# A change to a kernel

A Trainium2 kernel in Tile. Each change is traced through the code before it is run; then its result is given, and at the end why.

## The inputs

From the reference program:

~~~python
D_MODEL = 1024
BATCH = 1
SEQ = 1024
DEPTH = 1
N_MEM = 256
A_HEADS = 4
A_HEAD_DIM = 64
A_V_DIM = 2 * A_HEAD_DIM
B_GROUPS = ((128, 1), (512, 4), (2048, 16))
B_HEADS_PER_GROUP = 4
B_HEAD_DIM = 128
C_HEADS = 4
C_HEAD_DIM = 128
N_BRANCHES = 3
BRANCH_WIDTH = 512
D_FF = -(-8 * D_MODEL // (3 * 256)) * 256
Q_BLOCK = 128
EPS = 1e-6
ALIBI_MAX_BIAS = 8.0
A_QK_COLS = A_HEADS * 2 * A_HEAD_DIM
A_V_COLS = A_HEADS * A_V_DIM
B_COLS = len(B_GROUPS) * B_HEADS_PER_GROUP * B_HEAD_DIM
C_Q_COLS = C_HEADS * C_HEAD_DIM
IN_SIZES = (A_QK_COLS, A_QK_COLS, A_V_COLS, B_COLS, B_COLS, B_COLS, C_Q_COLS)
D_IN = sum(IN_SIZES)
kernel_name = 'gated_hybrid_diff_dilated_memory_block'
_drawn_inputs = setup_inputs
def setup_inputs(seed: int = 0) -> dict:
    key = jax.random.key(seed)
    ks = jax.random.split(key, 32)
    L = DEPTH
    def nrm(k, shape, fan_in):
        return jax.random.normal(k, shape, jnp.float32) * fan_in ** -0.5
    def gain(k, shape):
        return 1.0 + 0.02 * jax.random.normal(k, shape, jnp.float32)
    def small(k, shape, scale):
        return scale * jax.random.normal(k, shape, jnp.float32)
    return {
        'x': jax.random.normal(ks[0], (BATCH, SEQ, D_MODEL), jnp.float32),
        'mem': jax.random.normal(ks[1], (BATCH, N_MEM, D_MODEL), jnp.float32),
        'norm_mix': gain(ks[2], (L, D_MODEL)),
        'w_in': nrm(ks[3], (L, D_MODEL, D_IN), D_MODEL),
        'w_gate': nrm(ks[4], (L, D_MODEL, N_BRANCHES * D_MODEL), D_MODEL),
        'b_gate': small(ks[5], (L, N_BRANCHES * D_MODEL), 0.02),
        'a_q_norm': gain(ks[6], (L, A_HEAD_DIM)),
        'a_k_norm': gain(ks[7], (L, A_HEAD_DIM)),
        'a_lambda_q1': small(ks[8], (L, A_HEAD_DIM), 0.1),
        'a_lambda_k1': small(ks[9], (L, A_HEAD_DIM), 0.1),
        'a_lambda_q2': small(ks[10], (L, A_HEAD_DIM), 0.1),
        'a_lambda_k2': small(ks[11], (L, A_HEAD_DIM), 0.1),
        'a_subln': gain(ks[12], (L, A_V_DIM)),
        'b_q_norm': gain(ks[13], (L, B_HEAD_DIM)),
        'b_k_norm': gain(ks[14], (L, B_HEAD_DIM)),
        'mem_norm': gain(ks[15], (L, D_MODEL)),
        'w_mem_kv': nrm(ks[16], (L, D_MODEL, 2 * C_HEADS * C_HEAD_DIM), D_MODEL),
        'c_q_norm': gain(ks[17], (L, C_HEAD_DIM)),
        'c_k_norm': gain(ks[18], (L, C_HEAD_DIM)),
        'w_branch': nrm(ks[19], (L, N_BRANCHES, BRANCH_WIDTH, D_MODEL), BRANCH_WIDTH),
        'w_out': nrm(ks[20], (L, D_MODEL, D_MODEL), D_MODEL),
        'norm_ffn': gain(ks[21], (L, D_MODEL)),
        'w_ffn_gate': nrm(ks[22], (L, D_MODEL, D_FF), D_MODEL),
        'w_ffn_up': nrm(ks[23], (L, D_MODEL, D_FF), D_MODEL),
        'w_ffn_down': nrm(ks[24], (L, D_FF, D_MODEL), D_FF),
    }
def setup_inputs(seed=0):
    import zlib
    import numpy as np
    out = dict(_drawn_inputs(seed))
    spreads = {}
    factors = {'norm_mix': 3.427,
     'b_gate': 8.0,
     'a_q_norm': 6.006,
     'a_k_norm': 6.427,
     'a_lambda_k1': 8.0,
     'a_lambda_q2': 8.0,
     'a_subln': 6.875,
     'b_q_norm': 8.0,
     'b_k_norm': 8.0,
     'mem_norm': 8.0,
     'c_q_norm': 8.0,
     'c_k_norm': 8.0,
     'norm_ffn': 3.985}
    for name, (base, spread) in spreads.items():
        noise = np.random.default_rng([zlib.crc32(name.encode()), seed]).standard_normal(out[name].shape)
        drawn = base * np.exp(spread * noise) if base else spread * noise
        out[name] = __import__('jax').numpy.asarray(drawn.astype(out[name].dtype))
    for name, factor in factors.items():
        out[name] = (out[name] * factor).astype(out[name].dtype)
    return out
~~~

## The kernel

This version passes the check below. Parts that the changes do not touch are left out, as marked.

~~~python
import math
from functools import partial
from contextlib import ExitStack
import concourse.bass as bass
import concourse.tile as tile
from concourse import mybir
from concourse.masks import make_identity
from concourse._compat import with_exitstack
F32 = mybir.dt.float32
F32R = mybir.dt.float32r
F16 = mybir.dt.float16
I32 = mybir.dt.int32
AF = mybir.ActivationFunctionType
ALU = mybir.AluOpType
AX = mybir.AxisListType
PSUM = bass.MemoryType.PSUM
DRAM = bass.MemoryType.DRAM
P = 128
D = 1024
T = 1024
KT = D // P
NMEM = 256
AH = 4
BH = 4
DFF = 2816
NF = DFF // P
EPS = 1e-6
LAMBDA_INIT = 0.8 - 0.6
BIG = 1e30
A4 = 20
EV_BUFS = {"g": 5, "s": 4, "c": 2, "ws": 2}
EARLY = 3
NG = 12
C_FIRST, C_STEP, A_FIRST, A_STEP, B_FIRST, B_STEP = 2, 0.375, 18, 1.0, 52, 1.64
C_LAG, A_LAG, B_LAG, END_LAG = 1, 0, 8, 2
A_AHEAD = (0, 1, 1, 1, 1, 1, 0, 0)
JOBS_AHEAD = 2
X_ADD = "10011000 00000000"
X_LOW = "00110001 11101110"
KV_LOW = "1110 0000 0111 1011"
T_LOW = "1101 0101 0101 0101"
GATE_ADD = "11011"
T_ORDER = (("T1", (0, 1, 2, 3)), ("T3", (0, 1, 2)), ("T4", (0, 1, 2, 3)), ("T3", (3,)))
SLOPE_A = [2.0 ** (-8.0 * (i + 1) / AH) for i in range(AH)]
SLOPE_B = [2.0 ** (-8.0 * (i + 1) / 12) for i in range(12)]
UNITS = ([(h, 4 + h) for h in range(4)] + [(8, 9), (10, 11)] + [(12 + n, 24 + n) for n in range(12)]
         + [(36 + h, 40 + h) for h in range(4)] + [(44, 45), (46, 47)])
U_AQK, U_AV, U_BQK, U_BV = 0, 4, 6, 18
PK_NMIX, PK_NMEM, PK_NFFN, PK_BG = 0, 8, 16, 24
PK_AQ, PK_AK, PK_SUB, PK_BQ, PK_BK, PK_CQ, PK_CK = range(48, 55)
PK_LAM = 56
PK_COLS = PK_LAM + 4 * 64
@with_exitstack
def hybrid_block_kernel(ctx: ExitStack, tc: tile.TileContext, xT, memT, w_ab, w_cq, w_kv,
                        w_gate, w_br, w_out, w_fg, w_fu, w_fd, pk_d, strip_d, bias0_d, bias1_d, bias2_d, out):
    nc = tc.nc
    def pool(name, bufs=1, space=None, stack=ctx):
        kw = {} if space is None else {"space": space}
        if space is not DRAM:
            kw["reuse_waits"] = "tile"
        return stack.enter_context(tc.tile_pool(name=name, bufs=bufs, **kw))
    def rsqrt(tp, val, n, shape, names, bufs=None):
        z, t = (tp.tile(shape, F32, name=m, bufs=bufs) for m in names)
        nc.scalar.activation(t, val, AF.Ln, bias=cst[:, {64: 0, 128: 1, D: 3, 0: 4}[n]:][:, :1])
        nc.scalar.activation(z, t, AF.Exp, bias=cst[:, 2:3], scale=-0.5)
        nc.vector.tensor_mul(t, z, z)
        nc.vector.scalar_tensor_tensor(out=t, in0=val, scalar=n * EPS, in1=t, op0=ALU.add, op1=ALU.mult)
        nc.vector.scalar_tensor_tensor(out=z, in0=t, scalar=1.5, in1=z, op0=ALU.subtract, op1=ALU.mult, reverse0=True)
        return z
    nc.scalar.preload_act_table_set("natural_log_exp_and_others")
    dram = pool("dram", space=DRAM)
    V, G = nc.vector, nc.gpsimd
    spill = [dram.tile([P, 4, T], F32, name=f"spill{b}") for b in range(3)]
    const = pool("const")
    ident = const.tile([P, P], F32, name="ident")
    make_identity(nc, ident)
    pk = const.tile([P, PK_COLS], F32, name="pk")
    nc.sync.dma_start(out=pk, in_=pk_d)
    cst = const.tile([P, 5], F32, name="cst")
    for i, v in enumerate((64 * EPS, 128 * EPS, -0.5 * math.log(2.0), D * EPS, 0.0)):
        nc.vector.memset(cst[:, i:i + 1], v)
    ones = const.tile([P, P], F32, name="ones")
    nc.vector.memset(ones, 1.0)
    gk = const.tile([P, 8], F32, name="gk")
# ... lines 85 to 91 left out
    gx, gf = (const.tile([P, KT], F32, name=f"g{m}") for m in "xf")
    for g, col in ((gx, PK_NMIX), (gf, PK_NFFN)):
        nc.vector.tensor_scalar(out=g, in0=pk[:, col:col + KT], scalar1=(2.0 * D) ** 0.5, scalar2=None, op0=ALU.mult)
    lams = const.tile([P, 4], F32, name="lams")
    nlam = lams[:, 3:4]
    wp = pool("wp")
    mmp = pool("mmp", 2, PSUM)
    in_turn = tc.keep_in_program_order
    def load_pieces(src, nk, cols, engs=((nc.scalar.copy, nc.gpsimd),), then=None):
        kp = 512 // cols
        pieces = []
        for k0 in range(0, nk, 2 * kp):
            kn = min(2 * kp, nk - k0)
            raw = wp.tile([P, 1024], F32, name="raw", bufs=3)[:, :kn * cols]
            dma = nc.sync.dma_start(out=raw.rearrange("p (a b) -> p a b", b=cols), in_=src[:, k0:k0 + kn])
            if then:
                in_turn(dma)
                then.pop()()
            for k1 in range(0, kn, kp):
                w = min(kp, kn - k1) * cols
                r = raw[:, k1 * cols:k1 * cols + w]
                wh = wp.tile([P, 512], F32R, name="wh", bufs=8)[:, :w]
                wl = wp.tile([P, 512], F32R, name="wl", bufs=8)[:, :w]
                hi, lo = engs[len(pieces) % len(engs)]
                hi(wh, r)
                lo.tensor_sub(wl, r, wh.bitcast(F32))
                pieces.append((wh, wl))
        def at(k):
            i = (k % kp) * cols
            return [t[:, i:i + cols] for t in pieces[k // kp]]
        return at
    big = pool("big", 16)
    hT = [[big.tile([P, 2, 512], F32R, name="t4") for _ in range(KT)] for _ in range(2)]
    att = ctx.enter_context(ExitStack())
    banks = ExitStack()
    def bank_pools():
        return pool("spp", 3, PSUM, banks), pool("tpp", 2, PSUM, banks), pool("opp", 1, PSUM, banks)
    spp, tpp, opp = bank_pools()
    small = pool("small", 3, stack=att)
    def ps_tile(pl, name):
        return pl.tile([P, 512], F32, name=name)
    def project(lhs, pair, w):
        ps = ps_tile(mmp, "mm").rearrange("p (a b) -> p a b", a=2)
        for i in range(2):
            cols = slice((2 * pair + i) * P, (2 * pair + i + 1) * P)
            for kt in range(KT):
                wh, wl = w(kt)
                aH, aL = (lhs[kt][:, s, cols] for s in range(2))
                nc.tensor.matmul(ps[:, i], lhsT=aH, rhs=wh, start=kt == 0, stop=False)
                nc.tensor.matmul(ps[:, i], lhsT=aH, rhs=wl, start=False, stop=False)
                nc.tensor.matmul(ps[:, i], lhsT=aL, rhs=wh, start=False, stop=kt == KT - 1)
        return ps
    strict = [False]
    def pe(ins):
        return in_turn(ins) if strict[0] else ins
    def matmul(out_, l, r, start=True, stop=True):
        return pe(nc.tensor.matmul(out_, lhsT=l, rhs=r, start=start, stop=stop))
    def transpose(out_, in_):
        return pe(nc.tensor.transpose(out=out_, in_=in_, identity=ident))
    def accumulate(ps, w, r, start, stop):
        (wh, wl), (rh, rl) = w, r
        matmul(ps, wh, rh, start, False)
        matmul(ps, wh, rl, False, False)
        matmul(ps, wl, rh, False, stop)
    def product(ps, w, nk, rhs):
        for k in range(nk):
            accumulate(ps, w(k), rhs(k), k == 0, k == nk - 1)
        return ps
    low = [G]
    def half_products(bank, src, rs, nk):
        n = nk * P
        ps = bank()
        wh = wp.tile([P, 512], F32R, name="wh", bufs=8)[:, :n]
        wl = wp.tile([P, 512], F32R, name="wl", bufs=8)[:, :n]
        nc.scalar.copy(wh, src)
        low[0].tensor_sub(wl, src, wh.bitcast(F32))
        return product(ps, lambda k: [t[:, k * P:(k + 1) * P] for t in (wh, wl)], nk, lambda k: [rs[k][:, i] for i in range(2)])
    def halves(srcs, i, nk):
        raw = wp.tile([P, 1024], F32, name="raw", bufs=3)[:, :2 * nk * P].rearrange("p (a b) -> p a b", a=2)
        srcs(i, raw)
        return raw[:, 0], raw[:, 1]
    def first_block(bank, srcs, rs, nk, u2, c11):
        a11, a12 = halves(srcs, 0, nk)
        nc.scalar.copy(u2, half_products(bank, a11, rs["11"], nk))
        nc.vector.tensor_add(c11, half_products(bank, a12, rs["21"], nk), u2)
    def quad(bank, srcs, rs, nk, outs, sums, u2=None):
        (a11, a12), (a21, a22) = (halves(srcs, i, nk) for i in range(2))
        def prod(src, op):
            return half_products(bank, src, rs[op], nk)
# ... lines 181 to 188 left out
        nc.vector.tensor_sub(s2, a22, a11)
        nc.vector.tensor_add(u2, prod(s2, "T2"), u2)
        nc.vector.tensor_sub(a12, a12, s2)
        nc.vector.tensor_add(u3, prod(a11, "T3"), u2)
        nc.vector.tensor_add(a21, a21, a22)
        nc.vector.tensor_sub(c21, u3, prod(a22, "T4"))
        yield 1, 0, c21
        pc = prod(a21, "T1")
        nc.vector.tensor_add(u3, pc, u3)
        yield 1, 1, u3
# ... lines 199 to 201 left out
    def split(dst, src, eng):
        nc.scalar.copy(dst[:, 0], src)
        eng.tensor_sub(dst[:, 1], src, dst[:, 0].bitcast(F32))
    def pieces(w):
        return lambda i, dst: nc.sync.dma_start(out=dst.rearrange("p a (k m) -> p (a k) m", m=P), in_=w[i])
    def norm_rows(nat, n, width, eng=nc.gpsimd):
        nat = nat[:, :n]
        seg = 256 // width
        ss = small.tile([P, 16], F32, name="ss")[:, :n * seg]
        for i in range(0, n, 2):
            sq = natp.tile([P, 2, 256], F32, name="sq", bufs=1)
            nc.scalar.activation(sq, nat[:, i:i + 2], AF.Square)
            nc.vector.reduce_sum(ss[:, i * seg:(i + 2) * seg], sq.rearrange("p a (s b) -> p (a s) b", b=width), axis=AX.X)
        rs = rsqrt(small, ss, width, [P, n * seg], [f"n{n * seg}{m}" for m in "zw"])
        v = nat.rearrange("p a (s b) -> p (a s) b", b=width)
        eng.tensor_mul(v, v, rs[:, :, None].broadcast_to([P, n * seg, width]))
    def rows(n):
        return natp.tile([P, 4, 256], F32, name="nat")[:, :n]
    def store(d, c, nat):
        nc.sync.dma_start(out=d[c], in_=nat)
    def load_rows(pl, d, c):
        nat = pl.tile([P, 4, 256], F32, name="nat", bufs=2)
        nc.sync.dma_start(out=nat, in_=d[c])
        return nat
    def transposes(blocks):
        tp = ps_tile(tpp, "tp")
        for i, b in enumerate(blocks):
            transpose(tp[:, i * P:(i + 1) * P], b)
        return tp
    proj = [dram.tile([2, P, 4, 256], F32, name=f"proj{u}") for u in range(len(UNITS))]
    proj_c = [dram.tile([2, P, 4, 256], F32, name=f"projc{u}") for u in range(2)]
    hopd = {(x, k): dram.tile([P, 2, 512], F32, name=f"hop{x}{k}") for x in ("T1", "T3", "T4") for k in range(4)}
    ckd, cvd = (dram.tile([P, 1024], F32, name=f"c{x}d") for x in "kv")
    vd = [dram.tile([16, 64, P], F32, name=f"vd{h}") for h in range(BH)]
    kst = att.enter_context(ExitStack())
    natp = pool("natp", 5, stack=kst)
    kvp = pool("kvp", stack=kst)
    ckT = kvp.tile([P, 4, NMEM], F32, name="ckT")
    cV = kvp.tile([P, 2, 512], F32, name="cV")
# ... lines 241 to 247 left out
    with ExitStack() as pst:
        tq = pool("tq", 12, stack=pst)
        mT = []
        for k in range(KT // 2):
            t = tq.tile([P, 2, 512], F32R, name="t4")
            mT += [t[:, :, :NMEM], t[:, :, NMEM:]]
        st = pst.enter_context(ExitStack())
        xp = pool("xp", stack=st)
        XE, XL, KVE = ([[(V, G)[int(c)] for c in w] for w in p.split()] for p in (X_ADD, X_LOW, KV_LOW))
        def gained(dst, src, col):
            g = pk[:, col:col + 1]
            nc.scalar.activation(dst[:, 0], src, AF.Copy, scale=g)
            nc.vector.scalar_tensor_tensor(out=dst[:, 1], in0=src, scalar=g, in1=dst[:, 0].bitcast(F32),
                                           op0=ALU.mult, op1=ALU.subtract)
        def load_x(c):
            xs = [xp.tile([P, 2, 512], F32, name="xn", bufs=4) if i < 2 else tq.tile([P, 2, 512], F32, name="t4")
                  for i in range(4)]
            for i, t in enumerate(xs):
                in_turn(nc.sync.dma_start(out=t, in_=xT[i * 2 * P:(i + 1) * 2 * P, c * 512:(c + 1) * 512].rearrange("(a p) t -> p a t", p=P)))
            return [xs[k // 2][:, k % 2] for k in range(KT)]
        def scaled(c, xs):
            acc = xp.tile([P, 512], F32, name="xa")
            for k, x in enumerate(xs):
                sq = xp.tile([P, 512], F32, name="xs", bufs=3) if k else acc
# ... lines 272 to 281 left out
        def load_mem(i):
            in_turn(nc.sync.dma_start(out=ms[i], in_=memT[i * 4 * P:(i + 1) * 4 * P].rearrange("(a p) t -> p a t", p=P)))
            for k in range(4 * i, 4 * i + 4):
                gained(mT[k], ms[i][:, k % 4], PK_NMEM + k)
        load_mem(0)
        w0 = load_pieces(w_kv[0], KT, 256, [(nc.vector.tensor_copy, e) for e in KVE[0]], [partial(load_mem, 1), lambda: None])
        def mem_kv(u):
            ps = project(mT, 0, load_pieces(w_kv[u], KT, 256, [(nc.vector.tensor_copy, e) for e in KVE[u]]) if u else w0)
            dst = rows(2) if u < 2 else cV[:, :, (u - 2) * 256:(u - 1) * 256]
            for i in range(2):
                nc.scalar.activation(dst[:, i], ps[:, i], AF.Copy, scale=rm[:, i:i + 1])
            return dst
# ... lines 294 to 306 left out
        hs = [load_x(0)]
        ck.append(mem_kv(1))
        scaled(0, hs[0])
        hs.append(load_x(1))
        scaled(1, hs[1])
        hops = {"11": hT[0][:4], "21": hT[0][4:], "22": hT[1][4:], "T1": [], "T2": [], "T3": [], "T4": []}
        def hop(name, pl, ks=range(4)):
            for k in ks:
                x = diffs[name][k]
                t = pl.tile([P, 2, 512], F32R, name="t4")
                split(t, x, (V, G)[int(T_LOW.split()[int(name[1]) - 1][k])])
                hops[name].append(t)
        for u in range(2):
            norm_rows(ck[u], 2, 128, nc.vector)
# ... lines 321 to 326 left out
        for c in range(2):
# ... lines 328 to 333 left out
            if c == 0:
                diffs = {f"T{i}": [] for i in range(1, 5)}
                for k in range(4):
# ... lines 337 to 342 left out
                    V.tensor_sub(b22, t2s[:, k % 2], b21)
                    for x, t in (("T1", b11), ("T3", b12), ("T2", t2s[:, k % 2]), ("T4", b22)):
                        diffs[x].append(t)
                for x, ks in T_ORDER:
                    hop(x, tq, ks)
        hop("T2", big)
        st.close()
        lp = pool("lp", stack=pst)
        turn = [0]
        def bank1():
            turn[0] += 1
            pl, name = ((mmp, "mm"), (spp, "sp"), (spp, "sp"), (mmp, "mm"), (spp, "sp"), (opp, "op"))[turn[0] % 6]
            return ps_tile(pl, name)
        def project2(u):
            raws = []
            for i in range(4):
                pl, name = ((wp, "raw"), (lp, "rawp"))[i % 2]
                r = pl.tile([P, 1024], F32, name=name, bufs=3)
                nc.sync.dma_start(out=r.rearrange("p (a b) -> p a b", b=256),
                                  in_=w_ab[u + i // 2][:, 4 * (i % 2):4 * (i % 2) + 4])
                raws.append(r)
            a11, a12, a21, a22 = raws
            def put(src):
                ps = []
                for k in range(2):
                    wh = wp.tile([P, 512], F32R, name="wh", bufs=8)
                    wl = wp.tile([P, 512], F32R, name="wl", bufs=8)
                    r = src[:, k * 512:(k + 1) * 512]
                    nc.scalar.copy(wh, r)
                    nc.gpsimd.tensor_sub(wl, r, wh.bitcast(F32))
                    ps.append((wh, wl))
                return lambda k: [t[:, (k % 2) * 256:(k % 2 + 1) * 256] for t in ps[k // 2]]
            def prod(w, op):
                for j in range(2):
                    ps = bank1().rearrange("p (a b) -> p a b", a=2)
                    for i in range(2):
                        cols = slice((2 * j + i) * P, (2 * j + i + 1) * P)
                        for k in range(4):
                            wh, wl = w(k)
                            aH, aL = (hops[op][k][:, s, cols] for s in range(2))
                            nc.tensor.matmul(ps[:, i], lhsT=aH, rhs=wh, start=k == 0, stop=False)
                            nc.tensor.matmul(ps[:, i], lhsT=aH, rhs=wl, start=False, stop=False)
                            nc.tensor.matmul(ps[:, i], lhsT=aL, rhs=wh, start=False, stop=k == 3)
                    yield slice(2 * j, 2 * j + 2), ps
            s1, s2 = (lp.tile([P, 1024], F32, name="ws", bufs=3) for _ in range(2))
            us = [wp.tile([P, 2, 256], F32, name="eg", bufs=3) if i % 4 else lp.tile([P, 2, 256], F32, name="pu")
# ... lines 389 to 400 left out
            nc.vector.tensor_sub(s2, a12, s2)
            for j, ps in prod(w, "T2"):
                nc.vector.tensor_add(us[j.start // 2], ps, us[j.start // 2])
            c21 = rows(4)
            for j, ps in prod(put(a11), "T3"):
                nc.vector.tensor_add(c21[:, j], ps, us[j.start // 2])
            c12, c22 = rows(4), rows(4)
# ... lines 408 to 434 left out
    strip = ap.tile([P, 27 * 64], F16, name="strip")
    def load_queries_keys(h):
        return [load_rows(ap, proj[U_AQK + h], c) for c in range(2)]
    gates = [dram.tile([P, T], F32, name=f"gate{n}") for n in range(3 * KT)]
    gatep = [[dram.tile([P, 512], F32, name=f"gatep{q}{i}") for i in range(2)] for q in range(NG)]
    def left(src):
        wh = wp.tile([P, 512], F32R, name="wh", bufs=8)
        wl = wp.tile([P, 512], F32R, name="wl", bufs=8)
        nc.scalar.copy(wh, src)
        nc.gpsimd.tensor_sub(wl, src, wh.bitcast(F32))
        return lambda k: [t[:, k * P:(k + 1) * P] for t in (wh, wl)]
    def block(w, rhs):
        ps = bank_f()
        for k in range(4):
            if k:
                yield
            accumulate(ps, w(k), rhs(k), k == 0, k == 3)
        return ps
    def hop_block(w, op):
        return block(w, lambda k: [hops[op][k][:, i] for i in range(2)])
    def gate_ab(q):
        a, u = {}, []
        def prep_11():
            (a[11], a[12]), (a[21], a[22]) = (halves(pieces((w_gate[q], w_gate[q + NG])), i, 4) for i in range(2))
            gate_engs[0].tensor_add(a[21], a[21], a[22])
            gate_engs[1].tensor_sub(a[22], a[21], a[11])
            return left(a[11])
        def run_11(w):
            u.append(early_sum())
            nc.scalar.copy(u[0], (yield from hop_block(w, "11")))
        def run_21(w):
            c11 = early_sum()
            nc.vector.tensor_add(c11, (yield from hop_block(w, "21")), u[0])
            nc.sync.dma_start(out=gates[q][:, :512], in_=c11)
        def prep_t2():
            gate_engs[2].tensor_sub(a[12], a[12], a[22])
            return left(a[22])
        def run_t2(w):
            nc.vector.tensor_add(u[0], (yield from hop_block(w, "T2")), u[0])
            nc.sync.dma_start(out=gatep[q][0], in_=u[0])
        def run_22(w):
            c12 = early_sum()
            nc.vector.tensor_add(c12, (yield from hop_block(w, "22")), u[0])
            nc.sync.dma_start(out=gatep[q][1], in_=c12)
        return ((prep_11, run_11), (lambda: left(a[12]), run_21), (prep_t2, run_t2), (lambda: left(a[12]), run_22))
    def gate_cd(q):
        a, c = {}, {}
        def prep_t3():
            raw = wp.tile([P, 1024], F32, name="raw", bufs=3)
            a[11], c["u"] = raw[:, :512], raw[:, 512:]
            nc.sync.dma_start(out=a[11].rearrange("p (k m) -> p k m", m=P), in_=w_gate[q][:, :4])
            nc.sync.dma_start(out=c["u"], in_=gatep[q][0])
            a[21], a[22] = halves(pieces((w_gate[q], w_gate[q + NG])), 1, 4)
            gate_engs[3].tensor_sub(a[11], a[11], a[21])
            return left(a[11])
        def run_t3(w):
            c[12], c[22] = early_sum(), early_sum()
            nc.sync.dma_start(out=c[12], in_=gatep[q][1])
            nc.vector.tensor_add(c["u"], (yield from hop_block(w, "T3")), c["u"])
        def prep_t1():
            gate_engs[4].tensor_add(a[21], a[21], a[22])
            return left(a[21])
        def run_t1(w):
            ps = yield from hop_block(w, "T1")
            nc.vector.tensor_add(c[22], ps, c["u"])
            nc.vector.tensor_add(c[12], ps, c[12])
            nc.sync.dma_start(out=gates[q + NG][:, 512:], in_=c[22])
            nc.sync.dma_start(out=gates[q][:, 512:], in_=c[12])
        def run_t4(w):
            nc.vector.tensor_sub(c["u"], c["u"], (yield from hop_block(w, "T4")))
            nc.sync.dma_start(out=gates[q + NG][:, :512], in_=c["u"])
# ... lines 506 to 508 left out
    def early_sum():
        return wp.tile([P, 512], F32, name="eg", bufs=3)
    def reload(x):
        hops[x] = [big.tile([P, 2, 512], F32R, name="t4") for _ in range(4)]
        for k in range(4):
            nc.sync.dma_start(out=hops[x][k].bitcast(F32), in_=hopd[x, k])
    def jobs():
        for q in range(NG - 2):
            yield from gate_ab(q)
        two = [gate_ab(q) for q in range(NG - 2, NG)]
        yield from two[0][:2]
        yield from two[1][:2]
        yield lambda: [reload(x) for x in ("T3", "T1")], None
        yield from two[0][2:]
        yield from two[1][2:]
        yield lambda: reload("T4"), None
        for q in range(NG):
            yield from gate_cd(q)
    def blocks_in_turn(todo):
        ready = []
        def more(n):
            while len(ready) < n:
                job = next(todo, None)
                if job is None:
                    return
                got = job[0]()
                if job[1]:
                    ready.append((got, job[1]))
# ... lines 537 to 546 left out
    def some_blocks(share):
        while fill and done[0] < share:
            if next(fill[0], fill) is fill:
                fill.pop(0)
            else:
                done[0] += 1
    def some_gates(share, step=None, lag=0):
        if step is not None:
            steps.append(step)
        with ExitStack() as s_:
            if len(steps) > lag:
                s_.enter_context(tc.issue_after(steps[-1 - lag].ins))
            some_blocks(4 * share)
    with ExitStack() as st:
        cp = pool("cp", stack=st)
        ckT = cp.tile([P, 4, NMEM], F32, name="ckT")
        nc.sync.dma_start(out=ckT.rearrange("p a b -> p (a b)"), in_=ckd)
        cV = cp.tile([P, 2, 512], F32, name="cV")
# ... lines 565 to 568 left out
        for u in range(2):
            qT = [cp.tile([P, T], F32, name="cqT", bufs=4) for _ in range(2)]
# ... lines 571 to 575 left out
            for hh in range(2):
                h = 2 * u + hh
                for c in range(2):
                    pT = cp.tile([P, 2, 512], F32, name="cpT", bufs=2)
                    for i in range(4):
# ... lines 581 to 583 left out
                        nm = small.tile([P, 2], F32, name="cnm")
                        nc.vector.tensor_reduce(out=nm[:, 0:1], in_=sp, op=ALU.min, axis=AX.X)
                        pr = cp.tile([P, NMEM], F32, name="cpr", bufs=3)
                        nc.scalar.activation(pr, sp, AF.Exp, bias=nm[:, 0:1], scale=-1.0, accum_out=nm[:, 1:2])
                        rl = small.tile([P, 1], F32, name="crl")
# ... lines 589 to 595 left out
                    oc = cp.tile([P, 512], F32, name="oc", bufs=2)
# ... lines 597 to 600 left out
    with ExitStack() as st:
        aq = pool("aq", stack=st)
        spa = pool("spa", 2, PSUM, st)
        tpp = pool("tpa", 1, PSUM, st)
        opp = pool("opa", 1, PSUM, st)
        def load_values(h):
            v = ap.tile([P, 4, 256], F32, name="nat", bufs=2).rearrange("p a b -> p (a b)").rearrange("p (k e) -> p k e", k=KT)
            for r2 in range(2):
                for s0 in range(2):
                    vs = proj[U_AV + h // 2].rearrange("c p (a b) e -> p c a b e", a=2)[64 * s0:64 * s0 + 64, :, r2, :,
                                                                                      (h % 2) * P:(h % 2 + 1) * P]
                    vd_ = v[64 * r2:64 * r2 + 64].rearrange("p (b t c) e -> p c t b e", b=2, t=2)[:, :, s0]
                    for r1 in range(2):
                        nc.sync.dma_start(out=vd_[:, r1], in_=vs[:, r1])
            return v
        def split_values(v):
            vH = ap.tile([P, KT, P], F32R, name="vH")
            vL = ap.tile([P, KT, P], F32R, name="vL")
            nc.scalar.copy(vH, v)
            nc.gpsimd.tensor_sub(vL, v, vH.bitcast(F32))
            return vH, vL
        own = (slice(0, 64), slice(64, P))
        def queries_keys(h, nats):
            QS = [aq.tile([P, T], F32R, name="qs", bufs=4) for c in range(2)]
            KA = [aq.tile([P, T], F32R, name="ka", bufs=4) for c in range(2)]
            KB = [aq.tile([P, T], F32R, name="kb", bufs=4) for c in range(2)]
# ... lines 627 to 649 left out
        def scores(qk, h, n, m, lc):
            QS, KA, KB = qk
            off = (11 - (8 * (n % 2) + n // 2)) * 64
            sp = spa.tile([P, T], F32, name="sp")
# ... lines 654 to 657 left out
            tt = aq.tile([P, T], F32, name="s4", bufs=4)
            nm = small.tile([P, 1], F32, name="anm")
# ... lines 660 to 663 left out
        def difference(pr, lc):
            rl = small.tile([P, 1], F32, name="arl")
            nc.vector.reciprocal(rl, lc[:, 1:2])
            nc.vector.scalar_tensor_tensor(out=rl, in0=lc[:, 0:1], scalar=nlam, in1=rl, op0=ALU.mult, op1=ALU.mult)
            nc.vector.scalar_tensor_tensor(out=pr[0], in0=pr[1], scalar=rl, in1=pr[0], op0=ALU.mult, op1=ALU.add)
        def turned(pr, pts, e):
            tp = spa.tile([P, T], F32, name="sp")
            for k in range(KT):
                transpose(tp[:, k * P:(k + 1) * P], pr[0][:, k * P:(k + 1) * P])
            tv = tp.rearrange("p (a b) -> p a b", a=KT)
            hi, lo = (t[:, :, e * P:(e + 1) * P] for t in pts)
            nc.scalar.copy(hi, tv)
            nc.vector.tensor_sub(lo, tv, hi.bitcast(F32))
        def outputs(h, pair, pts, lcs, v):
# ... lines 678 to 687 left out
            u_ = ap.tile([P, 256], F32, name="au")
            sq = ap.tile([P, 256], F32, name="asq")
# ... lines 690 to 695 left out
            vs_ = small.tile([P, 2], F32, name="avs")
# ... lines 697 to 706 left out
        def blocks(n):
            some_blocks(done[0] + n)
# ... lines 709 to 717 left out
        def score(i, m):
            if i < len(todo):
                h, n = todo[i]
                if i % 2 == 0 and m == 0:
                    sums_of[i // 2] = small.tile([P, 2, 2], F32, name="alc", bufs=4)
                tt, last = scores(qks[h], h, n, m, sums_of[i // 2][:, i % 2])
                exps[i, m] = tt
                if m:
                    steps.append(last)
        score(0, 0)
        score(0, 1)
        some_blocks(4 * A_FIRST)
        for i, (h, n) in enumerate(todo):
            if n == 0 and h < AH - 1:
                ahead = queries_keys(h + 1, load_queries_keys(h + 1))
            if i % 2 == 0:
                pts = [aq.tile([P, KT, 256], F32R, name=f"pt{x}") for x in "HL"]
            pr = [exps.pop((i, m)) for m in range(2)]
            difference(pr, sums_of[i // 2][:, i % 2])
            score(i + 1, 0)
            blocks(2 if n % 2 else 1)
            if n % 2 == 0:
                next(behind, None)
            score(i + 1, 1)
            if n % 2 == 0:
                next(behind, None)
            else:
                blocks(1)
            turned(pr, pts, n % 2)
# ... lines 747 to 763 left out
    with ExitStack() as st:
        up = pool("up", stack=st)
        bp = pool("bp", stack=st)
        bias0 = bp.tile([P, 256], F32, name="bias0")
        bias1 = bp.tile([P, 512], F32, name="bias1")
        bias2 = bp.tile([P, 128], F32, name="bias2")
        for t, s in ((bias0, bias0_d), (bias1, bias1_d), (bias2, bias2_d)):
            nc.sync.dma_start(out=t, in_=s)
        biases = (bias0, bias1, bias2)
        mix, oT = [], {}
        def fetch_out(b):
            for k in range(4):
                for c in range(2):
                    oT[b, k, c] = big.tile([P, 2, 512], F32R, name="t4")
                    t = bp.tile([P, 512], F32, name="oa", bufs=2)
                    nc.sync.dma_start(out=t, in_=spill[b][:, k, c * 512:(c + 1) * 512])
                    split(oT[b, k, c], t, nc.gpsimd)
        def branch_a():
            yield lambda: fetch_out(0), None
            def run(d, c):
                def products_(w):
                    if c == 0:
                        mix.append(big.tile([P, 2, 512], F32, name="t4"))
                    nc.scalar.copy(mix[d][:, c], (yield from block(w, lambda k: [oT[0, k, c][:, i] for i in range(2)])))
                return products_
            for d in range(KT):
                ws = []
                def prep(d=d, ws=ws):
                    ws.append(load_pieces(w_br[d], 4, P))
                    return ws[0]
                yield prep, run(d, 0)
                yield lambda ws=ws: ws[0], run(d, 1)
            yield lambda: fetch_out(2), None
        fill.append(blocks_in_turn(branch_a()))
        some_gates(B_FIRST, lag=0)
        def operands(h, g):
            slope = SLOPE_B[4 * g + h]
            bw = (256, 512, 128)[g]
            bias = bp.tile([P, 512], F32, name="bias", bufs=2)[:, :bw]
            nc.gpsimd.tensor_scalar(out=bias, in0=biases[g], scalar1=slope, scalar2=None, op0=ALU.mult)
            qT = bp.tile([P, T], F32, name="bqT", bufs=2)
            kT = bp.tile([P, T], F32, name="bkT", bufs=2)
            for c in range(2):
# ... lines 807 to 809 left out
                if g == 0:
                    nc.scalar.copy(qT.rearrange("p (n r j) -> p r n j", n=8, r=16)[:, 8 * c:8 * c + 8],
                                   tp.rearrange("p (r n j) -> p r n j", r=8, n=8))
                else:
                    nc.scalar.copy(qT[:, cs], tp)
                tp = transposes([nat[:, i, P:2 * P] for i in range(4)])
                nc.scalar.activation(kT[:, cs], tp, AF.Copy, scale=gk[:, 1:2])
            if g == 0:
                vt = bp.tile([P, 9, P], F32, name="vc", bufs=2)
# ... lines 819 to 822 left out
            else:
                vt = bp.tile([P, KT, P], F32, name="bvt", bufs=2)
                vu, vi = (U_BV + h, 1) if g == 1 else (U_BV + 4 + h // 2, h % 2)
                for c in range(2):
                    nc.sync.dma_start(out=vt[:, 4 * c:4 * c + 4], in_=proj[vu][c][:, :, vi * P:(vi + 1) * P])
# ... lines 828 to 830 left out
        for h in range(BH):
            st_mc = bp.tile([P, 3, 2, 8], F32, name="mc", bufs=2)
            U = []
            for g in range(3):
# ... lines 835 to 837 left out
                u_ = up.tile([P, T], F32, name=f"u{g}", bufs=2)
                U.append(u_)
                nms, ls = st_mc[:, g, 0], st_mc[:, g, 1]
                if g == 0:
                    kv_ = kT.rearrange("p (r j) -> p r j", r=16)
                    b0 = bias.rearrange("p (r j) -> p r j", r=16)
                    for q4 in range(2):
                        op = ps_tile(opp, "op")
                        for i in range(4):
# ... lines 847 to 852 left out
                            tt = bp.tile([P, 256], F32, name="bt", bufs=3)[:, :16 * w]
# ... lines 854 to 856 left out
                            pr = bp.tile([P, 256], F32, name="bpr", bufs=3)
                            t3 = tt.rearrange("p (r j) -> p r j", r=16)
                            tp = ps_tile(tpp, "tp")
                            pT = bp.tile([P, 4, P], F32, name="bpT", bufs=3)
# ... lines 861 to 865 left out
                            else:
                                l2 = small.tile([P, 2], F32, name="bl2")
                                parts = [(0, 64), (64, 128)] if n == 0 else [(0, 128), (128, 64)]
                                j0 = 0
                                for k, (o, z) in enumerate(parts):
# ... lines 871 to 878 left out
                            if w == 16:
                                nc.scalar.copy(pT[:, 0:2], tp[:, :256].rearrange("p (a b) -> p a b", a=2))
                            else:
                                for k, (o, z) in enumerate(parts):
                                    nc.scalar.copy(pT[:z, k], tp[:z, k * P:(k + 1) * P])
# ... lines 884 to 890 left out
                elif g == 1:
                    for q4 in range(2):
                        op = ps_tile(opp, "op")
                        for r2 in range(2):
                            r = 2 * q4 + r2
                            tp = ps_tile(tpp, "tp")
                            pT = bp.tile([P, 4, P], F32, name="bpT", bufs=3)
                            for hi in range(2):
# ... lines 899 to 902 left out
                                tt = bp.tile([P, 256], F32, name="bt", bufs=3)
# ... lines 904 to 906 left out
                                pr = bp.tile([P, 256], F32, name="bpr", bufs=3)
# ... lines 908 to 917 left out
                else:
                    for q4 in range(2):
                        op = ps_tile(opp, "op")
                        tp = ps_tile(tpp, "tp")
                        pT = bp.tile([P, 4, P], F32, name="bpT", bufs=3)
# ... lines 923 to 928 left out
                        for i in range(4):
                            n = 4 * q4 + i
                            ii = slice(i * P, (i + 1) * P)
                            tt = bp.tile([P, 256], F32, name="bt", bufs=3)[:, :P]
# ... lines 933 to 935 left out
                            pr = bp.tile([P, 256], F32, name="bpr", bufs=3)[:, :P]
# ... lines 937 to 946 left out
            mr = bp.tile([48, P], F32, name="mr", bufs=1)
            nc.vector.tensor_copy(mr, tp)
            md = dram.tile([3, 2, T], F32, name="md", bufs=2)
# ... lines 950 to 953 left out
            mm_ = bp.tile([P, 3, 2, 8], F32, name="mm_", bufs=1)
            nc.sync.dma_start(out=mm_, in_=md.rearrange("g q (p i) -> p g q i", i=8))
            mn = bp.tile([P, 2, 8], F32, name="mn", bufs=1)
            nc.vector.tensor_tensor(out=mn[:, 0], in0=mm_[:, 0, 0], in1=mm_[:, 1, 0], op=ALU.min)
            nc.vector.tensor_tensor(out=mn[:, 0], in0=mn[:, 0], in1=mm_[:, 2, 0], op=ALU.min)
            eg = bp.tile([P, 3, 8], F32, name="eg", bufs=1)
            el = bp.tile([P, 3, 8], F32, name="el", bufs=1)
# ... lines 961 to 967 left out
            wd = dram.tile([3, T], F32, name="wd", bufs=2)
            nc.sync.dma_start(out=wd.rearrange("g (p i) -> p g i", i=8), in_=eg)
            W = up.tile([P, 3, T], F32, name="W", bufs=1)
# ... lines 971 to 978 left out
    att.close()
    pb = pool("pb", 6, PSUM)
    ev = pool("ev")
    a4 = pool("a4", A4)
    turn = [0]
    def bank():
        turn[0] += 1
        return ps_tile(mmp, "mm") if turn[0] % 4 == 0 else ps_tile(pb, "pb")
    def t4(pl, dt=F32R):
        return pl.tile([P, 2, 512], dt, name="t4")
    def t2(name):
        return ev.tile([P, 512], F32, name=name, bufs=EV_BUFS[name])
    CS = [slice(c * 512, (c + 1) * 512) for c in range(2)]
    def right(pl, src, eng):
        t = t4(pl)
        split(t, src, eng)
        return t
    def rights(blocks, pls, gain, scale):
        rs, t2s = {}, []
        n = len(blocks)
        def make(name, srcs):
            rs[name] = [right(pls[name][i], x, V) for i, x in enumerate(srcs)]
        for i, ((b11, b12), (b21, b22)) in enumerate(blocks):
            for b, g in ((b12, i), (b22, i + n)):
                V.scalar_tensor_tensor(out=b, in0=b, scalar=gain[:, g:g + 1], in1=scale, op0=ALU.mult, op1=ALU.mult)
            V.tensor_sub(b11, b12, b11)
            t2s.append(t2("s"))
            V.tensor_sub(t2s[-1], b22, b11)
            rs.setdefault("T2", []).append(right(pls["T2"][i], t2s[-1], V))
        for (b11, b12), (b21, b22) in blocks:
            V.tensor_sub(b12, b22, b12)
        make("T3", [b[0][1] for b in blocks])
        for i, ((b11, b12), (b21, b22)) in enumerate(blocks):
            V.tensor_sub(b21, t2s[i], b21)
        make("T4", [b[1][0] for b in blocks])
        make("T1", [b[0][0] for b in blocks])
        make("22", [b[1][1] for b in blocks])
        return rs
    def outs(*tags):
        return [partial(t2, tag) for tag in tags]
    sums, = outs("ws")
    G_OUTS, S_OUTS = outs(*"gggg"), outs(*"ssss")
    def blocks_of(ts_):
        return [[[t[:, c] for c in range(2)] for t in p_] for p_ in ts_]
    def gate_of(n, c):
        g = t2("g")
        nc.sync.dma_start(out=g, in_=gates[n][:, CS[c]])
        nc.scalar.activation(g, g, AF.Sigmoid, bias=pk[:, PK_BG + n:PK_BG + n + 1])
        return g
    x1 = mix
    x1d = dram.tile([KT, P, T], F32, name="x1d")
    def branch(b, d, c, wb):
        return product(bank(), wb, 4, lambda k: (oT[b, k, c][:, 0], oT[b, k, c][:, 1]))
    def gated(b, d, c, wb):
        g = gate_of(b * KT + d, c)
        V.tensor_mul(g, branch(b, d, c, wb), g)
        V.tensor_add(mix[d][:, c], mix[d][:, c], g)
    def whole_gate(n):
        g = t4(a4, F32)
        nc.sync.dma_start(out=g.rearrange("p a b -> p (a b)"), in_=gates[n])
        nc.scalar.activation(g, g, AF.Sigmoid, bias=pk[:, PK_BG + n:PK_BG + n + 1])
        return g
    def gated_first(d, wb):
        g0, g2 = whole_gate(d), whole_gate(2 * KT + d)
        V.tensor_mul(mix[d], mix[d], g0)
        for c in range(2):
            V.tensor_mul(g2[:, c], branch(2, d, c, wb), g2[:, c])
        V.tensor_add(mix[d], mix[d], g2)
    mh, wo, pss = {}, {}, {}
    def split_mix(d, c, pl):
        mh[d, c] = right(pl, mix[d][:, c], V)
    def load_out(d):
        raw = wp.tile([P, 1024], F32, name="raw", bufs=3)
        nc.sync.dma_start(out=raw.rearrange("p (k m) -> p k m", m=P), in_=w_out[d])
        wo[d] = [right(a4, raw[:, i * 512:(i + 1) * 512], G) for i in range(2)]
    def out_block(d, c):
        xt = t2("c")
        nc.sync.dma_start(out=xt, in_=xT[d * P:(d + 1) * P, CS[c]])
        ps = bank()
        for k in range(KT):
            accumulate(ps, [wo[d][k // 4][:, i, k % 4 * P:(k % 4 + 1) * P] for i in range(2)],
                       [mh[k, c][:, i] for i in range(2)], k == 0, k == KT - 1)
        x = x1[d][:, c]
        V.tensor_add(x, ps, xt)
        nc.sync.dma_start(out=x1d[d][:, CS[c]], in_=x)
        sq = t2("s")
        nc.scalar.activation(sq, x, AF.Square)
        if c not in pss:
            pss[c] = [ps_tile(mmp, "mm"), 0]
        pss[c][1] += 1
        nc.tensor.matmul(pss[c][0], lhsT=ones, rhs=sq, start=pss[c][1] == 1, stop=pss[c][1] == KT)
    def row_scale(c):
        return rsqrt(ev, pss[c][0], D, [P, 512], ("g", "g"), EV_BUFS["g"])
    h2 = {"11": [], "21": []}
    def norm_first(k, r, rst):
        i = k + 4 * (r == "21")
        V.scalar_tensor_tensor(out=x1[i][:, 0], in0=x1[i][:, 0], scalar=gf[:, i:i + 1], in1=rst, op0=ALU.mult, op1=ALU.mult)
        h2[r].append(right(big if k % 2 else a4, x1[i][:, 0], V))
    for d in range(KT):
        gated_first(d, load_pieces(w_br[2 * KT + d], 4, P))
    for c in range(2):
        for k in range(4):
            o = t2("c")
            nc.sync.dma_start(out=o, in_=spill[1][:, k, CS[c]])
            oT[1, k, c] = right(a4, o, G)
    for d in range(KT):
        gated(1, d, 0, load_pieces(w_br[KT + d], 4, P))
        split_mix(d, 0, big)
    for d in range(KT):
        load_out(d)
        out_block(d, 0)
        gated(1, d, 1, load_pieces(w_br[KT + d], 4, P))
    tc.keep_in_program_order(nc.scalar.preload_act_table_set("natural_log_exp_and_others"))
    for d in range(KT):
        split_mix(d, 1, a4 if d < 4 else big)
    rst = row_scale(0)
    for n, d in enumerate(reversed(range(KT))):
        out_block(d, 1)
        norm_first(n % 4, ("11", "21")[n // 4], rst)
    HF = NF // 2
    OPS = ("11", "21", "T2", "T3", "T4", "T1", "22")
    actd = {op: dram.tile([P, HF, 512], F32, name=f"act{op}") for op in OPS}
    gs, early = {}, {}
    def gate(f, i, c, blk):
        nc.scalar.activation(blk, blk, AF.Silu)
        gs[f, i, c] = blk
    def act(f, i, c, blk):
# ... lines 1106 to 1111 left out
        if i == c:
            nc.sync.dma_start(out=actd["22" if i else "11"][:, f], in_=t)
        elif i:
            nc.sync.dma_start(out=actd["21"][:, f], in_=t)
        else:
            right_sums(f)
    def right_sums(f):
        if f < EARLY:
            gs[f, 0, 0] = t2("c")
            nc.sync.dma_start(out=gs[f, 0, 0], in_=actd["11"][:, f])
        (b11, b12), (b21, b22) = [[gs.pop((f, i, c)) for c in range(2)] for i in range(2)]
        t1, t4_, t2_ = [ups.pop((f, i, c)) for i, c in ((0, 1), (1, 0), (1, 1))]
        V.tensor_sub(t1, b12, b11)
        V.tensor_sub(b12, b22, b12)
        V.tensor_sub(t2_, b22, t1)
        V.tensor_sub(t4_, t2_, b21)
        for op, t in (("T1", t1), ("T3", b12), ("T2", t2_), ("T4", t4_)):
            nc.sync.dma_start(out=actd[op][:, f], in_=t)
    ups = {}
    stages = ((w_fg, G_OUTS, gate), (w_fu, S_OUTS, act))
    def ahead(f):
        for w, to, then in stages:
            u2, c11 = t2("g") if 2 * f + (w is w_fu) < 3 else early_sum(), t2("c")
            first_block(partial(ps_tile, pb, "pb"), pieces((w[f],)), h2, 4, u2, c11)
            early[f, then] = u2
            then(f, 0, 0, c11)
    rst = row_scale(1)
    for f in range(EARLY):
        low[0] = V if f else G
        ahead(f)
    bl = blocks_of([(x1[k], x1[k + 4]) for k in range(4)])
    h2 |= rights(bl, {**{x: [a4] * 4 for x in ("T2", "T1", "T3", "T4")}, "22": [big] * 4}, gf, rst)
    wd, groups = {}, [range(k, min(k + 2, HF)) for k in range(0, HF, 2)]
    def load_down(i, j, pls):
        for g, pl in zip(groups, pls):
            t = t4(pl, F32)[:, :len(g)]
            nc.sync.dma_start(out=t, in_=w_fd[i][:, j * HF + g[0]:j * HF + g[0] + len(g)])
            for k in g:
                wd[i, j, k] = t[:, k - g[0]]
    for f in range(HF):
        for w, to, then in stages:
            low[0] = V if f == 0 and w is w_fg else G
            for b in quad(bank, pieces((w[f], w[f + HF])), h2, 4, to, sums, early.get((f, then))):
                then(f, *b)
        if f == 0:
            load_down(0, 0, [big] * 6)
    def down(op, left):
        ps = [bank() for _ in range(4)]
        for g in groups:
            raw = wp.tile([P, 1024], F32, name="raw", bufs=3).rearrange("p (a b) -> p a b", a=2)[:, :len(g)]
            nc.sync.dma_start(out=raw, in_=actd[op][:, g[0]:g[0] + len(g)])
            for k in g:
                r = right(a4, raw[:, k - g[0]], V)
                src = left(k)
                wh = wp.tile([P, 512], F32R, name="wh", bufs=8)
                wl = wp.tile([P, 512], F32R, name="wl", bufs=8)
# ... lines 1168 to 1172 left out
    def store_out(i, d, c, t, eng=None):
        d += 4 * i
        if eng is not None:
            x = early_sum()
            nc.sync.dma_start(out=x, in_=x1d[d][:, CS[c]])
            eng.tensor_add(t, t, x)
        nc.sync.dma_start(out=out[d * P:(d + 1) * P, CS[c]], in_=t)
    def s2_of(k):
        a11, a12, a21, a22 = (wd[i, j, k] for i in range(2) for j in range(2))
        V.tensor_sub(a11, a11, a21)
        s2 = sums()
        V.tensor_sub(s2, a22, a11)
        V.tensor_sub(a12, a12, s2)
        return s2
    def s1_of(k):
        V.tensor_add(wd[1, 0, k], wd[1, 0, k], wd[1, 1, k])
        return wd[1, 0, k]
    load_down(0, 1, [big] * 6)
    u2s, u3s = [t2("g") for _ in range(4)], [t2("s") for _ in range(4)]
    for d, ps in enumerate(down("11", lambda k: wd[0, 0, k])):
        nc.scalar.copy(u2s[d], ps)
    load_down(1, 0, [big] * 4 + [a4] * 2)
    for d, ps in enumerate(down("21", lambda k: wd[0, 1, k])):
        t = t2("c")
        V.tensor_add(t, ps, u2s[d])
        store_out(0, d, 0, t, G)
    load_down(1, 1, [a4] * 6)
    for d, ps in enumerate(down("T2", s2_of)):
        V.tensor_add(u2s[d], ps, u2s[d])
    for d, ps in enumerate(down("T3", lambda k: wd[0, 0, k])):
        V.tensor_add(u3s[d], ps, u2s[d])
    for d, ps in enumerate(down("T4", lambda k: wd[1, 1, k])):
        t = t2("c")
        V.tensor_sub(t, u3s[d], ps)
        store_out(1, d, 0, t, G)
    for d, ps in enumerate(down("T1", s1_of)):
        V.tensor_add(u3s[d], ps, u3s[d])
        store_out(1, d, 1, u3s[d], G)
# ... lines 1211 to 1217 left out
_INS = ["xT", "memT", "w_ab", "w_cq", "w_kv", "w_gate", "w_br", "w_out", "w_fg", "w_fu", "w_fd",
        "pk", "strip", "bias0", "bias1", "bias2"]
def _layout(inputs):
# ... lines 1221 to 1223 left out
    def tok(v):
        return v.reshape(64, 4, 4, -1).transpose(2, 1, 0, 3).reshape(T, -1)
    a["xT"] = tok(i["x"][0]).T
    a["memT"] = i["mem"][0].T
    def kblocks(w, cols):
        k, n = w.shape
        return w.reshape(k // P, P, n // cols, cols).transpose(2, 1, 0, 3)
    w = kblocks(i["w_in"][0], P)
    def pairs(ps):
        return np.stack([np.concatenate([w[c] for c in u], axis=-1) for u in ps])
# ... lines 1234 to 1242 left out
    def cols(v):
        return v.reshape(-1, P).T
    lam = np.concatenate([i[n][0] for n in ("a_lambda_q1", "a_lambda_k1", "a_lambda_q2", "a_lambda_k2")])
    a["pk"] = np.concatenate([
        cols(i["norm_mix"][0]), cols(i["mem_norm"][0]), cols(i["norm_ffn"][0]), cols(i["b_gate"][0]),
        np.tile(i["a_q_norm"][0], 2)[:, None], np.tile(i["a_k_norm"][0], 2)[:, None], cols(i["a_subln"][0]),
# ... lines 1249 to 1254 left out
    def masked(dist, ok):
        return np.where(ok, dist, BIG).astype(np.float32)
# ... lines 1257 to 1267 left out
def kernel(**inputs):
# ... lines 1269 to 1272 left out
    args = [nc.dram_tensor(f"in_{n}", v.shape, mybir.dt.from_np(v.dtype), kind="ExternalInput").ap()
            for n, v in arrays.items()]
    args.append(nc.dram_tensor("out_0", (D, T), F32, kind="ExternalOutput").ap())
# ... lines 1276 to 1281 left out
~~~

## The check

Each version is built for the chip and then run in the instruction-level simulator with its race detector on. The run must end, and the outputs must be finite and agree with the reference within bounds. A version can fail by a data race, a semaphore race, a deadlock, NaN or inf, wrong values, a read of memory that it has not written, or a refusal by the build. The simulator fills memory that was never written with NaN and refuses most reads of bytes that still belong to an earlier tile. Tile gives a tile its slot at its first write; tiles of one tag take their slots in the order in which the code first writes them, while other ready work may be reordered; a deadlock over slots is found when the kernel is built.

## Change 1, to the kernel above

~~~diff
--- before.py
+++ after.py
@@ -27,7 +27,7 @@
 EPS = 1e-6
 LAMBDA_INIT = 0.8 - 0.6
 BIG = 1e30
-A4 = 20
+A4 = 16
 EV_BUFS = {"g": 5, "s": 4, "c": 2, "ws": 2}
 EARLY = 3
 NG = 12
@@ -979,6 +979,7 @@
     att.close()
     pb = pool("pb", 6, PSUM)
     ev = pool("ev")
+    a4x = pool("a4x", 4)
     a4 = pool("a4", A4)
     turn = [0]
     def bank():
@@ -1050,7 +1051,7 @@
     def load_out(d):
         raw = wp.tile([P, 1024], F32, name="raw", bufs=3)
         nc.sync.dma_start(out=raw.rearrange("p (k m) -> p k m", m=P), in_=w_out[d])
-        wo[d] = [right(a4, raw[:, i * 512:(i + 1) * 512], G) for i in range(2)]
+        wo[d] = [right(a4 if d < 6 else a4x, raw[:, i * 512:(i + 1) * 512], G) for i in range(2)]
     def out_block(d, c):
         xt = t2("c")
         nc.sync.dma_start(out=xt, in_=xT[d * P:(d + 1) * P, CS[c]])
@@ -1073,14 +1074,14 @@
     def norm_first(k, r, rst):
         i = k + 4 * (r == "21")
         V.scalar_tensor_tensor(out=x1[i][:, 0], in0=x1[i][:, 0], scalar=gf[:, i:i + 1], in1=rst, op0=ALU.mult, op1=ALU.mult)
-        h2[r].append(right(big if k % 2 else a4, x1[i][:, 0], V))
+        h2[r].append(right(big if k % 2 else a4x if r == "11" else a4, x1[i][:, 0], V))
     for d in range(KT):
         gated_first(d, load_pieces(w_br[2 * KT + d], 4, P))
     for c in range(2):
         for k in range(4):
             o = t2("c")
             nc.sync.dma_start(out=o, in_=spill[1][:, k, CS[c]])
-            oT[1, k, c] = right(a4, o, G)
+            oT[1, k, c] = right(a4 if c else a4x, o, G)
     for d in range(KT):
         gated(1, d, 0, load_pieces(w_br[KT + d], 4, P))
         split_mix(d, 0, big)
@@ -1140,7 +1141,7 @@
         low[0] = V if f else G
         ahead(f)
     bl = blocks_of([(x1[k], x1[k + 4]) for k in range(4)])
-    h2 |= rights(bl, {**{x: [a4] * 4 for x in ("T2", "T1", "T3", "T4")}, "22": [big] * 4}, gf, rst)
+    h2 |= rights(bl, {**{x: [a4] * 4 for x in ("T2", "T3", "T4")}, "T1": [a4x] * 2 + [a4] * 2, "22": [big] * 4}, gf, rst)
     wd, groups = {}, [range(k, min(k + 2, HF)) for k in range(0, HF, 2)]
     def load_down(i, j, pls):
         for g, pl in zip(groups, pls):
~~~

### Trace

1. The diff, hunk by hunk.
- `A4 = 20` becomes `A4 = 16`: pool `a4`, tag `t4`, SBUF, loses four slots.
- `a4x = pool("a4x", 4)` is opened between `ev` and `a4`: four slots, tag `t4` of its own.
- `load_out`: `wo[6]` and `wo[7]` (two tiles each) go to `a4x`.
- `norm_first`: even `k` of "11" goes to `a4x`, even `k` of "21" to `a4`, odd `k` to `big`.
- `oT[1, k, 0]` goes to `a4x`, `oT[1, k, 1]` to `a4`.
- `rights`: "T1" takes `a4x` for i=0,1 and `a4` for i=2,3.
No PSUM bank, explicit wait, shape or arithmetic line changes.

2. Space and names. `t4` makes `[P, 2, 512]` of a 4-byte type, 4096 bytes per partition. Before: 20 × 4096 = 81920 bytes. After: (16 + 4) × 4096 = 81920. Growth is zero. `a4x` is bound before every use, and `big if k % 2 else a4x if r == "11" else a4` groups as `big if odd, else (a4x or a4)`. The "T1" list has four entries for i=0..3.

3. Can the gate tiles starve 16 slots? `gated_first` takes `g0` and `g2` for d=0..7, 16 tiles in all. Each pair's last reader is `V.tensor_add(mix[d], mix[d], g2)` or the multiply by `g0`, in the same call. None is kept, so every slot comes back.

4. `oT[1, k, c]`. c=0, k=0..3 fills `a4x` (4 of 4). c=1, k=0..3 takes 4 of `a4` as gate tiles free. `branch` reads `oT[b, k, c]` by key, so pool identity does not matter. c=0 is last read by `gated(1, 7, 0, ...)`, before any `load_out`.

5. The out-projection loop, by trips.
- d=0: `wo[0]` makes `a4` 4+2 = 6.
- d=3: 4+8 = 12.
- d=5: 4+12 = 16, exactly full, with no `a4` request left in this loop.
- d=6 and d=7: four tiles of `a4x`. Are its slots free? The `oT[1, k, 0]` readers all precede them in code and need nothing from `wo`, so yes.
`gated(1, d, 1)` needs `oT[1, k, 1]`, which is already written. No cycle appears.

6. `split_mix(d, 1, a4 if d < 4 else big)`. Four `a4` tiles are wanted beside 12 live `wo` tiles. The other four held `oT[1, k, 1]`, last read by `gated(1, 7, 1, ...)`, earlier in code. Count: 12+4 = 16. `big` holds eight `mix` tiles and, after `out_block(7, 0)` ends the reads of `mh[k, 0]`, four `mh[k, 1]`.

7. The reversed loop is where a too-early request could hang.
- n=0: `out_block(7, 1)` finishes with `wo[7]`, freeing two `a4x` slots; `norm_first(0, "11")` takes one.
- n=1: `big`, 8+4+1 = 13. `wo[6]` is freed.
- n=2: `a4x` again; live there is 2.
- n=4: `a4` has lost `wo[5]`, `wo[4]`, `wo[3]`, so "21" k=0 fits. n=6 fits too.
- n=7: `big` reaches 8+4+4 = 16.
Would waiting for a `wo[6]` slot at n=0 lock up? `out_block(6, 1)` reads `wo`, `mh` and `xT`, none of which depends on the new `h2` tile, and its x1 column is c=1. The table says slots come from a free pool, and `wo[7]` supplies it.

8. `rights`, the tightest place. Live before: `a4` 2 ("21" k=0,2), `a4x` 2 ("11" k=0,2); all `wo` and `mh` are finished.
- T2: `a4` 2+4 = 6.
- T3: 10. T4: 14.
- T1: i=0,1 make `a4x` 4 of 4; i=2,3 make `a4` 16 of 16.
- "22": `big` holds 8 `x1` + 4 odd `h2` + 4 = 16.
One slot fewer in either pool would block; the count is exact and agrees with the old 4+16 = 20. `h2 |=` keeps "11" and "21", and `quad` reads each by name.

9. The down phase. `load_down(1, 0, [big] * 4 + [a4] * 2)` and `load_down(1, 1, [a4] * 6)` hold 8 `a4` tiles, where 20 slots left 12 and 16 leave 8 for `r = right(a4, raw[:, k - g[0]], V)`. Is every `r` kept over a pass? It is a local rebound at each k, beside per-k `wh`, `wl` from a ring of 8. The matmul lines of `down` are left out, so that lifetime is not shown in full; on the printed lines each k releases its `r`. The first `r` of "11" waits for the quads' `h2` tiles, whose readers are earlier in code. `a4x` has no request after T1.

10. New neighbours and races. No instruction was added or moved between engines: the same ScalarE copies and VectorE or GpSimd subtractions write SBUF tiles whole (`dst[:, 0]`, `dst[:, 1]`) before any matmul reads them. Reuse waits are generated per tile, as for the old slots, since `pool` sets `reuse_waits` for `a4x` too.

11. Weighing. No fault was found. The riskiest new access is the T1 write to the last two `a4x` slots beside the live "11" tiles; it is closed by `out_block(6, 1)` and `out_block(7, 1)` having ended the reads of `wo[6]` and `wo[7]`. The remaining doubt is the unseen body of `down` with four fewer spare slots. The forecast is that the version passes.

Verdict before the run: it passes the check (chance of passing: 94 in 100).

### Result

The version passed the check. It also gave the right result on a Trainium2 chip.

## Why change 1 passed

A near version deadlocked:

~~~text
DeadlockException: Deadlock detected!
Tile t4_14762 (needed by I-14763, InstTensorCopy from kernel.py::203) is waiting for a slot of tag 't4' (without tag= or offset=, a tile's tag is its name) of pool 'a4' (bufs=16); all of that tag's slots are held by t4_14141, t4_14146, t4_14151, t4_14156, t4_14377, t4_14380, t4_14442, t4_14445, t4_14506, t4_14509, t4_14570, t4_14573, t4_14634, t4_14637, t4_14698, t4_14701.
[cut]
~~~

From that version to this one:

~~~diff
--- before.py
+++ after.py
@@ -1052,5 +1052,5 @@
         raw = wp.tile([P, 1024], F32, name="raw", bufs=3)
         nc.sync.dma_start(out=raw.rearrange("p (k m) -> p k m", m=P), in_=w_out[d])
-        wo[d] = [right(a4, raw[:, i * 512:(i + 1) * 512], G) for i in range(2)]
+        wo[d] = [right(a4 if d < 6 else a4x, raw[:, i * 512:(i + 1) * 512], G) for i in range(2)]
     def out_block(d, c):
         xt = t2("c")
@@ -1075,5 +1075,5 @@
         i = k + 4 * (r == "21")
         V.scalar_tensor_tensor(out=x1[i][:, 0], in0=x1[i][:, 0], scalar=gf[:, i:i + 1], in1=rst, op0=ALU.mult, op1=ALU.mult)
-        h2[r].append(right(big if k % 2 else a4x, x1[i][:, 0], V))
+        h2[r].append(right(big if k % 2 else a4x if r == "11" else a4, x1[i][:, 0], V))
     for d in range(KT):
         gated_first(d, load_pieces(w_br[2 * KT + d], 4, P))
@@ -1092,5 +1092,5 @@
     tc.keep_in_program_order(nc.scalar.preload_act_table_set("natural_log_exp_and_others"))
     for d in range(KT):
-        split_mix(d, 1, a4x if d < 4 else big)
+        split_mix(d, 1, a4 if d < 4 else big)
     rst = row_scale(0)
     for n, d in enumerate(reversed(range(KT))):
@@ -1142,5 +1142,5 @@
         ahead(f)
     bl = blocks_of([(x1[k], x1[k + 4]) for k in range(4)])
-    h2 |= rights(bl, {**{x: [a4] * 4 for x in ("T2", "T1", "T3", "T4")}, "22": [big] * 4}, gf, rst)
+    h2 |= rights(bl, {**{x: [a4] * 4 for x in ("T2", "T3", "T4")}, "T1": [a4x] * 2 + [a4] * 2, "22": [big] * 4}, gf, rst)
     wd, groups = {}, [range(k, min(k + 2, HF)) for k in range(0, HF, 2)]
     def load_down(i, j, pls):
~~~

The place that decides is `load_out`; later places fill `a4` to 16 as well, but this one comes first. When its loop starts, `a4` (16 slots) holds four `oT[1, k, 1]` tiles, read until `gated(1, 7, 1, ...)`. Every `wo[d]` lives until `out_block(d, 1)`, after the loop. So `wo[0]` to `wo[5]` add 12 and fill `a4`. `right(a4 if d < 6 else a4x, ...)` sends the last four `wo` tiles to `a4x`, whose `oT[1, k, 0]` tiles had their last readers in the previous loop.

The near version wrote `right(a4, ...)` for all d. Its message lists 16 holders: four close ids, t4_14141 to t4_14156, likely `oT[1, k, 1]`, then six pairs up to t4_14698 and t4_14701, likely `wo[0]` to `wo[5]`. The waiting t4_14762 is likely the first tile of `wo[6]`. Every holder's last reader comes later in code, and in that build no slot returned.

With `wo[6]` and `wo[7]` filling `a4x`, `split_mix(d, 1, a4 if d < 4 else big)` also uses `a4`: 12 live `wo` plus four is 16. Left on `a4x`, it would wait for slots that only `out_block(7, 1)` and `out_block(6, 1)` free, and these need the split tiles (not run).

The rule comes from the code's order, the first-write slot rule stated in the check, and the message.

The trace in hindsight. Step 5 decided it: 4+12 = 16 in `a4`, then `wo[6]` and `wo[7]` in `a4x`, exactly where the near version stopped. Step 6 closed the follow-on count, 12+4 = 16. Step 8 recounts to 2+4+4+4+2 = 16 in `a4` and 2+2 = 4 in `a4x`. Step 11 names the T1 write as the riskiest access, while the near run broke at `load_out`; the reasons for that place already stood in step 5. Step 9 rested on left-out lines of `down`; the pass settles that its remaining slots (16-8 = 8) build without deadlock. The run on the chip gave the right result as well.

To carry over. When one tile pool is divided in two with the total unchanged, count each part's live tiles at every first write, and check that some holder's last reader comes earlier in code than the request.
